# A change to a kernel

A Trainium2 kernel in raw Bass. Each change is traced through the code before it is run; then its result is given, and at the end why.

## The inputs

From the reference program:

~~~python
D_MODEL = 2048
BATCH = 1
SEQ = 256
DEPTH = 1
POOL_WINDOWS = (2, 4, 8, 16)
POOL_GROUPS = 4
POOL_GROUP_DIM = D_MODEL // 16
POOL_WIDTH = POOL_GROUPS * POOL_GROUP_DIM
GDN_HEAD_DIM = 128
GDN_HEADS = (3 * D_MODEL // 8) // GDN_HEAD_DIM
GDN_WIDTH = GDN_HEADS * GDN_HEAD_DIM
GDN_CONV = 4
GDN_CHUNK = 64
LRU_BLOCK_DIM = 128
LRU_WIDTH = D_MODEL - POOL_WIDTH - GDN_WIDTH
LRU_BLOCKS = LRU_WIDTH // LRU_BLOCK_DIM
LRU_CONV = 4
LRU_C = 8.0
IN_SIZES = (POOL_WIDTH, GDN_WIDTH, GDN_WIDTH, GDN_WIDTH, GDN_WIDTH, GDN_HEADS, GDN_HEADS, LRU_WIDTH, LRU_WIDTH)
IN_COLS = POOL_WIDTH + 4 * GDN_WIDTH + 2 * GDN_HEADS + 2 * LRU_WIDTH
D_FF = 3 * D_MODEL
FFN_CONV = 3
EPS = 1e-6
DEPTH_2 = 2
CHUNK = 64
Q_BLOCK = 128
N_BRANCH = 3
BRANCH_WIDTH = D_MODEL // 2
A_NOPE = 128
A_ROPE = 64
A_V = 128
A_HEADS = BRANCH_WIDTH // A_V
A_Q_RANK = D_MODEL // 4
A_KV_RANK = D_MODEL // 8
A_ROPE_THETA = 10000.0
B_DK = 64
B_DV = 128
B_HEADS = BRANCH_WIDTH // B_DV
B_ROT = B_DK // 4
def setup_inputs(seed=0):
    out = dict(first_inputs(seed))
    for name, value in second_inputs(seed + 1).items():
        if name != "x":
            out[name + "_2"] = value
    return out
def setup_inputs(seed=0):
    import zlib
    import numpy as np
    out = dict(_drawn_inputs(seed))
    spreads = {}
    factors = {'norm1_w': 3.225,
     'pool_b': 8.0,
     'gdn_norm_w': 5.776,
     'lru_conv_b': 2.809,
     'lru_ba': 8.0,
     'lru_bx': 8.0,
     'norm2_w': 3.378,
     'g_pre_2': 4.1,
     'a_g_cq_2': 8.0,
     'a_g_ckv_2': 8.0,
     'a_g_q_2': 8.0,
     'a_g_k_2': 8.0,
     'b_g_q_2': 8.0,
     'b_g_k_2': 8.0,
     'b_g_sub_2': 8.0,
     'c_g_q_2': 8.0,
     'c_g_k_2': 8.0,
     'c_rel_bias_2': 4.687}
    for name, (base, spread) in spreads.items():
        noise = np.random.default_rng([zlib.crc32(name.encode()), seed]).standard_normal(out[name].shape)
        drawn = base * np.exp(spread * noise) if base else spread * noise
        out[name] = jnp.asarray(drawn.astype(out[name].dtype))
    for name, factor in factors.items():
        out[name] = (out[name] * factor).astype(out[name].dtype)
    return out
~~~

## The kernel

This version passes the check below. Parts that the changes do not touch are left out, as marked.

~~~python
from contextlib import ExitStack
import concourse.bass as bass
import numpy as np
from concourse import mybir
F32 = mybir.dt.float32
F32R = mybir.dt.float32r
ALU = mybir.AluOpType
ACT = mybir.ActivationFunctionType
AXIS = mybir.AxisListType
LN_EXP = "natural_log_exp_and_others"
P = 128
SEQ = 256
D = 2048
KT = D // P
DFF = 3 * D
EPS = 1e-6
UNIT = KT * P
NEG = -1e30
POOL_WINDOWS = (2, 4, 8, 16)
GH = 6
GC = 64
NCHUNK = SEQ // GC
LB = 6
LRU_C = 8.0
MIX_POOL, MIX_GDN, MIX_LRU = 0, 4, 10
FT = DFF // P
THIRDS = FT // KT
NL = 2
NH = 8
B_GDN, B_POOL, B_LRU, B_WOUT, B_FFN = 0, 6, 7, 10, 14
FFN_BODIES = 12
N_FIRST = B_FFN + THIRDS * FFN_BODIES
V1 = {}
_at = 0
for _name, _n in (("norm1", KT), ("norm2", KT), ("final", KT), ("gdn_conv", GH * 3 * 4), ("gdn_norm", 1),
                  ("lru_conv", LB * 4), ("lru_cb", LB), ("lru_ba", LB), ("lru_bx", LB), ("lru_lam", LB),
                  ("pool_b", 4), ("pool_scale", 4), ("ffn_conv", FT * 3), ("dt_bias", 2 * GH), ("a_log", 2 * GH)):
    V1[_name] = (_at, _n)
    _at += _n
V1_COLS = _at
V2 = {}
_at = 0
for _name, _n in (("pre", KT), ("cq", 4), ("ckv", 2), ("aq_n", 1), ("aq_r", 1), ("ak_n", 1), ("ak_r", 1),
                  ("bq", 1), ("bk", 1), ("bsub", 1), ("cq_h", 1), ("ck_h", 1), ("lam", 4)):
# ... lines 45 to 51 stand in the diff
        super().__init__()
        self.nc = nc
    def __missing__(self, name):
        self[name] = self.nc.alloc_semaphore(name=name)
        return self[name]
    def release(self, keep):
        done = [name for name in self if name not in keep]
        self.nc.clear_and_free_semaphores([self.pop(name) for name in done])
        self.nc.all_engine_barrier()
def first_constants():
    t = np.arange(P)
    chunk = t // GC
    upto = ((t[:, None] <= t[None, :]) & (chunk[:, None] == chunk[None, :])).astype(np.float32)
    levels = []
    for b in (1, 2, 4, 8, 16, 32):
        pair = t // (2 * b)
        low = ((pair[:, None] == pair[None, :]) & ((t // b)[:, None] % 2 == 1) & ((t // b)[None, :] % 2 == 0))
        levels.append((low.T if b == 1 else low).astype(np.float32))
    return np.concatenate([upto] + levels, 1)
def shared_constants():
    t = np.arange(P)
    return np.concatenate([np.eye(P, dtype=np.float32), np.ones((P, P), np.float32),
                           (t[:, None] // 64 == t[None, :] // 64).astype(np.float32)], 1)
def pool_counts():
    pos = np.arange(SEQ)
    inv = np.stack([1.0 / np.minimum(pos + 1, w) for w in POOL_WINDOWS]).astype(np.float32)
    return np.ascontiguousarray(np.broadcast_to(inv[None], (P, 4, SEQ)))
def build_program(nc, t, out):
    with ExitStack() as ctx:
        S = Semaphores(nc)
        def sb(name, cols, dtype=F32, scope=ctx):
            shape = [P] + (cols if isinstance(cols, list) else [cols])
            return scope.enter_context(nc.sbuf_tensor(name, shape, dtype))
        def at_least(eng, name, value):
            if isinstance(value, int) and value <= 0:
                return
            eng.wait_ge(S[name], value)
        raw = sb("raw", [4, UNIT])
        w_hi = sb("w_hi", [2, UNIT], F32R)
        w_lo = sb("w_lo", [2, UNIT], F32R)
        x = sb("x", [KT, SEQ])
        h = sb("h", [KT, 2 * SEQ], F32R)
        shared = sb("shared", 3 * P)
        ident, ones, ones64 = shared[:, 0:P], shared[:, P:2 * P], shared[:, 2 * P:3 * P]
        eps = sb("eps", 1)
        sqx = sb("sqx", [2, 2 * SEQ])
        rn = sb("rn", SEQ)
        tn = sb("tn", [2, 2 * SEQ])
        bank = [ctx.enter_context(nc.psum_tensor(f"bank{i}", [P, 512], F32)) for i in range(2)]
        m = [ctx.enter_context(nc.psum_tensor(f"m{i}", [P, 512], F32)) for i in range(6)]
        def load_unit(sp, n, b, src, cols=UNIT):
            at_least(sp, "lo_done", 8 * n + 2 * b - 6)
            sp.dma_start(raw[:, b, 0:cols], src).then_inc(S[f"raw_full{b}"], 16)
        def parts(cols):
            at = first_tiles(cols // P) * P
# ... lines 107 to 116 stand in the diff
            dve.wait_ge(S["hi_done"], 8 * n + 2 * b + k + 1)
            dve.tensor_tensor(w_lo[:, b % 2, c], raw[:, b, c], w_hi[:, b % 2, c].bitcast(F32),
                              ALU.subtract).then_inc(S["lo_done"], 1)
        def split_lo(dve, n, b, cols=UNIT):
            for k in range(2):
                split_lo_part(dve, n, b, k, cols)
        def wide_tile(pe, o, b, k, act, start, stop):
            c = slice(k * P, (k + 1) * P)
            pe.matmul(o[:, :], w_hi[:, b % 2, c], act, start=start, stop=False)
            return pe.matmul(o[:, SEQ:2 * SEQ], w_lo[:, b % 2, c], act[:, 0:SEQ], start=False, stop=stop)
        def unit(pe, n, b, act_of, o, tiles=KT, start=True, stop=True, ready=None):
            pe.wait_ge(S["lo_done"], 8 * n + 2 * b + 1)
            for k in range(tiles):
                if k == first_tiles(tiles):
                    pe.wait_ge(S["lo_done"], 8 * n + 2 * b + 2)
# ... lines 132 to 143 stand in the diff
            total = sum(nt for _, _, nt in outs)
            pe.wait_ge(S["lo_done"], 8 * n + 2 * b + 1)
            for o, t0, nt in outs:
                for k in range(t0, t0 + nt):
                    if k == first_tiles(total):
                        pe.wait_ge(S["lo_done"], 8 * n + 2 * b + 2)
                    act = act_of(k)
                    c = slice(k * P, (k + 1) * P)
# ... lines 152 to 157 stand in the diff
        def halves(o):
            return o[:, :].rearrange("p (v s) -> p s v", v=2)
        def gather(dve, n, b, out):
            dve.wait_ge(S["unit_done"], 4 * n + b + 1)
            dve.tensor_reduce(out, halves(bank[b % 2]), AXIS.X, ALU.add).then_inc(S[f"bank{b % 2}"], 1)
        def add_to_x(dve, n, b, ft, T):
            o = bank[b % 2]
            dve.wait_ge(S["unit_done"], 4 * n + b + 1)
            dve.tensor_tensor(x[:, ft, :], x[:, ft, :], o[:, SEQ:2 * SEQ].unsqueeze(1), ALU.add).then_inc(S["x_half"], 1)
            dve.wait_ge(S["x_half"], T + 1)
            dve.tensor_tensor(x[:, ft, :], x[:, ft, :], o[:, 0:SEQ].unsqueeze(1), ALU.add).then_inc(S[f"bank{b % 2}"], 1)
        def norm_act(act, nn, arrived=None):
            for c in range(8):
                if arrived is not None:
                    arrived(c)
                at_least(act, "norm_mm", 8 * nn + c - 1)
                act.activation(sqx[:, c % 2, :], x[:, 2 * c:2 * c + 2, :], ACT.Square).then_inc(S["norm_sq"], 1)
            act.wait_ge(S["norm_mm"], 8 * nn + 8)
            act.activation(rn[:, :], m[0][:, 0:SEQ], ACT.Ln, bias=eps[:, 0:1], scale=1.0 / D).then_inc(S["norm_r"], 1)
            act.wait_ge(S["norm_r"], 2 * nn + 1)
            act.activation(rn[:, :], rn[:, :], ACT.Exp, scale=-0.5).then_inc(S["norm_r"], 1)
        def norm_pe(pe, nn):
            for c in range(8):
                pe.wait_ge(S["norm_sq"], 8 * nn + c + 1)
                mm = pe.matmul(m[0][:, 0:SEQ], ones, sqx[:, c % 2, 0:SEQ], start=c == 0, stop=False)
                if c == 0:
                    mm.then_inc(S["tile_mm"], 1)
                pe.matmul(m[0][:, 0:SEQ], ones, sqx[:, c % 2, SEQ:2 * SEQ], start=False,
                          stop=c == 7).then_inc(S["norm_mm"], 1)
        def square_tile(act, T, k, b, gain=None):
            act.wait_ge(S["tile_mm"], T)
            act.activation(sqx[:, b % 2, 0:SEQ].unsqueeze(1), x[:, k, :], ACT.Square).then_inc(S["tile_sq"], 1)
            if gain is not None:
                act.activation(sqx[:, b % 2, SEQ:2 * SEQ].unsqueeze(1), x[:, k, :], ACT.Square, scale=gain).then_inc(S["tile_sq2"], 1)
        def sum_tile(pe, T, b, start, stop, width=SEQ, T2=None):
            pe.wait_ge(S["tile_sq"], T + 1)
            if T2 is not None:
                pe.wait_ge(S["tile_sq2"], T2 + 1)
            pe.matmul(m[0][:, 0:width], ones, sqx[:, b % 2, 0:width], start=start, stop=stop).then_inc(S["tile_mm"], 1)
        def factor_act(act, r, T, out):
            act.wait_ge(S["tile_mm"], T + 1)
            act.activation(out, m[0][:, 0:SEQ], ACT.Ln, bias=eps[:, 0:1], scale=1.0 / D).then_inc(S["norm_r"], 1)
            act.wait_ge(S["norm_r"], r + 1)
            act.activation(out, out, ACT.Exp, scale=-0.5).then_inc(S["norm_r"], 1)
        def norm_split_act(act, ns):
            for c in range(8):
                act.wait_ge(S["norm_t"], 16 * ns + 2 * c + 2)
                act.activation(h[:, 2 * c:2 * c + 2, 0:SEQ],
                               tn[:, c % 2, :].rearrange("p (k s) -> p k s", k=2), ACT.Copy).then_inc(S["norm_hi"], 1)
        def norm_split_dve(dve, r, ns, w):
            dve.wait_ge(S["norm_r"], r)
            for c in range(9):
                if c < 8:
                    at_least(dve, "norm_hi", 8 * ns + c - 1)
                    at_least(dve, "norm_lo", 8 * ns + c - 1)
                    for k in range(2):
                        dve.scalar_tensor_tensor(tn[:, c % 2, k * SEQ:(k + 1) * SEQ], x[:, 2 * c + k, :],
                                                 w[:, 2 * c + k:2 * c + k + 1], rn[:, :], ALU.mult,
                                                 ALU.mult).then_inc(S["norm_t"], 1)
                if c:
                    dve.wait_ge(S["norm_hi"], 8 * ns + c)
                    dve.wait_ge(S["norm_t"], 16 * ns + 2 * c)
                    pair = slice(2 * c - 2, 2 * c)
                    dve.tensor_tensor(h[:, pair, SEQ:2 * SEQ],
                                      tn[:, (c - 1) % 2, :].rearrange("p (k s) -> p k s", k=2),
                                      h[:, pair, 0:SEQ].bitcast(F32), ALU.subtract).then_inc(S["norm_lo"], 1)
        def normed(pe, ns):
            def ready(k):
                if k % 2 == 0:
                    pe.wait_ge(S["norm_lo"], 8 * ns + k // 2 + 1)
            return ready
        first_block(nc, t, ctx, S, locals())
        S.release(STREAM_SEMAPHORES)
        hybrid_layers(nc, t, out, ctx, S, locals())
def first_block(nc, t, ctx, S, g):
    sb, at_least = g["sb"], g["at_least"]
    load_unit, split_hi, split_lo, split_lo_part, unit, unit_tiles, of, gather, add_to_x = (
        g[k] for k in ("load_unit", "split_hi", "split_lo", "split_lo_part", "unit", "unit_tiles", "of", "gather", "add_to_x"))
    x, h, ident, ones, eps = (g[k] for k in ("x", "h", "ident", "ones", "eps"))
    bank, m, shared = g["bank"], g["m"], g["shared"]
# ... lines 238 to 241 left out
    with ExitStack() as scope:
        def buf(name, cols, dtype=F32):
            return sb(name, cols, dtype, scope)
# ... lines 245 to 249 left out
        def vec(name, k=None, n=1):
            a, cols = V1[name]
            return v1[:, a:a + cols] if k is None else v1[:, bass.ds(a + k, n)]
# ... lines 253 to 289 left out
        pd, py = sig, pre
# ... lines 291 to 310 left out
        def _(pool):
# ... lines 312 to 335 left out
            for i in range(LB // 2):
                at_least(pool, "gate_mm", 2 * i)
# ... lines 338 to 341 left out
        def _(act):
# ... lines 343 to 348 left out
            split_hi(act, 0, 0)
# ... lines 350 to 357 left out
            def take(i, b):
                act.wait_ge(S[f"bank{b % 2}"], 2 * i + b // 2 + 1)
                at_least(act, ("k_normed", "k_normed", "kv_tr")[b], i)
# ... lines 361 to 372 left out
            def head_side(i):
                def side(k):
                    if k == 0:
                        split_hi(act, i, 1)
                        sigmoid(i - 1, 3)
                    elif k == 1:
                        take(i, 0)
                        split_hi(act, i, 2)
                        activate(i, 0)
                        take(i, 1)
                        split_hi(act, i, 3)
                    elif k == 2:
                        activate(i, 1)
                        take(i, 2)
                        split_hi(act, i + 1, 0)
# ... lines 388 to 393 left out
            def pool_side(k):
                if k == 0:
                    split_hi(act, B_POOL, 1)
                    sigmoid(GH - 1, 3)
                elif k == 1:
                    split_hi(act, B_POOL, 2)
                    split_hi(act, B_POOL, 3)
                elif k == 2:
                    split_hi(act, B_POOL + 1, 0)
            def mix(j, side):
# ... lines 404 to 414 left out
                for k, (src, col) in enumerate(((0, egd), (0, bexpg), (2, beta))):
# ... lines 416 to 434 left out
            for b in range(3):
                if b < 2:
                    split_hi(act, 0, b + 1)
                take(0, b)
                activate(0, b)
                if b == 1:
                    split_hi(act, 0, 3)
# ... lines 442 to 446 left out
            split_hi(act, 1, 0)
# ... lines 448 to 479 left out
            def blocks(i, mix):
                n = B_LRU + i
                for s in range(2):
                    blk = 2 * i + s
                    split_hi(act, n, 2 * s + 1)
# ... lines 485 to 488 left out
                    at_least(act, "lru_b", i - 1)
                    act.activation(conv_of[i][:, s, :], pu[:, PADW:], ACT.Identity, bias=vec("lru_cb", blk),
                                   scale=vec("lru_conv", blk * 4 + 3)).then_inc(S["ltap0"], 1)
                    if s == 0:
                        split_hi(act, n, 2)
# ... lines 494 to 496 left out
                    if s == 1:
                        split_hi(act, n + 1, 0)
# ... lines 499 to 511 left out
            with act.Fori(0, 4) as i:
                for b in range(4):
                    split_hi(act, B_WOUT + i + (b + 1) // 4, (b + 1) % 4)
# ... lines 515 to 518 left out
            def ffn_third(third, last):
                n0 = B_FFN + third * FFN_BODIES
                with act.Fori(0, 8) as i:
                    n = n0 + i
                    for s in range(2):
                        pair = third * 16 + 2 * i + s
                        split_hi(act, n, 2 * s + 1)
# ... lines 526 to 531 left out
                        if s == 0:
                            split_hi(act, n, 2)
                        else:
                            split_hi(act, n + 1, 0)
                        act.wait_ge(S[f"ff_prod{s}"], third * 8 + i + 1)
                        act.wait_ge(S["unit_done"], 4 * n0)
                        act.activation(mixed[:, bass.ds(2 * i + s, 1), 0:SEQ], fp[:, s, :].unsqueeze(1),
                                       ACT.Copy).then_inc(S[f"ff_hi{s}"], 1)
                with act.Fori(0, 4) as i:
                    n = n0 + 8 + i
                    for b in range(4):
                        split_hi(act, n + (b + 1) // 4, (b + 1) % 4)
                        if last:
# ... lines 545 to 550 left out
        def _(dve):
# ... lines 552 to 557 left out
            def collect(i, b):
                at_least(dve, "silu", 4 * i + b - 3)
# ... lines 560 to 570 left out
            def gate_columns(j):
                at_least(dve, "grow", j)
# ... lines 573 to 632 left out
            def pool_in(b):
                at_least(dve, "pool_d", b)
# ... lines 635 to 660 left out
            def mix(j, side):
# ... lines 662 to 718 left out
                at_least(dve, "mix_hi", j)
# ... lines 720 to 812 left out
            def recur(i):
                dve.wait_ge(S["lru_b"], i + 1)
                at_least(dve, "mix_hi", GH + 4 + i)
# ... lines 816 to 824 left out
            def blocks(i, mix):
                n = B_LRU + i
                for s in range(2):
# ... lines 828 to 832 left out
                    at_least(dve, "lconv", 3 * blk)
# ... lines 834 to 850 left out
                    at_least(dve, "lru_y", i)
# ... lines 852 to 865 left out
            with dve.Fori(0, THIRDS) as third:
                n0 = B_FFN + third * FFN_BODIES
                with dve.Fori(0, 8) as i:
                    n = n0 + i
# ... lines 870 to 894 left out
                with dve.Fori(0, 4) as i:
                    n = n0 + 8 + i
# ... lines 897 to 900 left out
        def _(pe):
# ... lines 902 to 905 left out
            def free(n, b):
                at_least(pe, f"bank{b % 2}", 2 * n + b // 2)
# ... lines 908 to 917 left out
            def mix(j, fill):
                pe.wait_ge(S["qk_sq"], j + 1)
                at_least(pe, "xm", 5 * j)
# ... lines 921 to 923 left out
                at_least(pe, "vn", 4 * j)
# ... lines 925 to 932 left out
                at_least(pe, "wu_sb", j)
# ... lines 934 to 938 left out
                at_least(pe, "oy", j)
# ... lines 940 to 948 left out
                at_least(pe, "oln", j)
# ... lines 950 to 954 left out
                for lev in range(5):
                    k = 5 * j + lev
                    at_least(pe, "tu", k)
# ... lines 958 to 1002 left out
            for tok in range(2):
                o = m[1][:, 12 * tok:12 * tok + 12]
                for k in range(KT):
# ... lines 1006 to 1009 left out
                    last = pe.matmul(o, a_hi, ab_lo[:, k, :], start=False, stop=k == KT - 1)
            last.then_inc(S["ab_mm"], 1)
# ... lines 1012 to 1021 left out
            def pooled():
                pe.wait_ge(S["pool_w_in"], 16)
                pe.wait_ge(S["oss"], GH)
                for b in range(4):
                    pe.wait_ge(S["pool_d"], b + 1)
                    at_least(pe, "pool_y", b - 1)
                    pe.matmul(m[b % 2][:, 0:SEQ], pool_w[:, b, :], pd[:, b, :], start=True, stop=True).then_inc(S["pool_mm"], 1)
            def gates(i):
# ... lines 1030 to 1032 left out
                at_least(pe, "lru_ge", 4 * i)
# ... lines 1034 to 1064 left out
            def ffn_third(third, last):
                n0 = B_FFN + third * FFN_BODIES
                with pe.Fori(0, 8) as i:
                    n = n0 + i
# ... lines 1069 to 1073 left out
                if last:
                    pe.wait_ge(S["ff_prod1"], third * 8 + 8)
                    pe.wait_ge(S["ff_lo"], third * 16 + 16)
                    way_out(n0 + 8, True, 0, KT, 2 * SEQ)
                    with pe.Fori(1, 4) as i:
                        way_out(n0 + 8 + i, False, i, KT, 2 * SEQ)
                    last_sum(KT, 2 * SEQ)
                    return
                with pe.Fori(0, 4) as i:
                    n = n0 + 8 + i
# ... lines 1084 to 1092 left out
L_PRE, L_A, L_B, L_C, L_OUT, L_BODIES = 0, 2, 6, 22, 46, 50
L_COMB = (14, 30, 38)
F_PRE, F_A, F_COMB_A, F_B, F_COMB_B, F_C, F_COMB_C, F_OUT, F_ALL = 0, 6, 14, 30, 62, 78, 110, 126, 142
HALF, UQ = 8 * P, 12 * P
# ... lines 1097 to 1124 left out
def hybrid_layers(nc, t, out, ctx, S, g):
    sb, at_least = g["sb"], g["at_least"]
    load_unit, split_hi, split_lo, unit, unit_pieces, of, halves, gather, add_to_x = (
        g[k] for k in ("load_unit", "split_hi", "split_lo", "unit", "unit_pieces", "of", "halves", "gather", "add_to_x"))
# ... lines 1129 to 1132 left out
    with ExitStack() as scope:
        def buf(name, cols, dtype=F32):
            return sb(name, cols, dtype, scope)
# ... lines 1136 to 1161 left out
        def vec(l, name, n=None):
            a, cols = V2[name]
            return v2[:, bass.ds(l * V2_COLS + V2_AT + a, n or cols)]
# ... lines 1165 to 1217 left out
        def _(sp):
# ... lines 1219 to 1221 left out
            with sp.Fori(0, NL) as l:
# ... lines 1223 to 1225 left out
                for b in range(4):
                    if b < 2:
                        load_unit(sp, n + 1, b, t["w2"][l, 4 + b, :, :])
                    else:
                        load_unit(sp, n + 1, b, t["w_kr"][l, b - 2, :, :], HALF)
                with sp.Fori(0, NH // 2) as i:
                    for b in range(2):
                        load_unit(sp, n + L_A + i, b, t["w2"][l, F_A + 2 * i + b, :, :])
                    load_unit(sp, n + L_A + i, 2, t["w_uq"][l, i, :, :], UQ)
                    load_unit(sp, n + L_A + i, 3, t["w_ukv"][l, i, :, :], HALF)
                for l_head, f_head, br, f_comb in ((L_B, F_B, BR_A, F_COMB_A), (L_C, F_C, BR_B, F_COMB_B), (None, None, BR_C, F_COMB_C)):
# ... lines 1237 to 1240 left out
                    with sp.Fori(0, 8) as i:
                        for s in range(2):
                            load_unit(sp, n + L_COMB[br] + i, 2 * s, t["w2"][l, f_comb + 2 * i + s, :, :])
                            load_unit(sp, n + L_COMB[br] + i, 2 * s + 1, t["w_br"][l, br * KT + 2 * i + s, :, :], HALF)
                with sp.Fori(0, 4) as i:
                    for b in range(4):
                        load_unit(sp, n + L_OUT + i, b, t["w2"][l, F_OUT + 4 * i + b, :, :])
# ... lines 1248 to 1250 left out
            sp.wait_ge(S["raw_full0"], 16 * (N_FIRST + NL * L_BODIES + 1))
# ... lines 1252 to 1254 left out
        def _(pool):
# ... lines 1256 to 1261 left out
            with pool.Fori(0, NL) as l:
                def gated(T, e, last):
                    pool.wait_ge(S["z_sig"], T + 1)
                    at_least(pool, "o_gated", last)
# ... lines 1266 to 1279 left out
        def _(act):
# ... lines 1281 to 1296 left out
                act.wait_ge(S["h_ss"], T)
                act.activation(sq[:, k, :], src, ACT.Square).then_inc(S["h_sq"], 1)
            def norm(br, T, B=None):
                act.wait_ge(S["h_ss"], T + 1)
                act.wait_ge(S["qk_n"], 2 * T)
                if br == BR_B:
                    act.wait_ge(S["b_rope"], 3 * B)
                act.activation(rs, m[0][:, :].rearrange("p (k s) -> p k s", k=2), ACT.Ln, bias=eps[:, 0:1],
                               scale=1.0 / (64 if br == BR_B else P)).then_inc(S["h_ln"], 1)
                act.wait_ge(S["h_ln"], T + 1)
                act.activation(rs, rs, ACT.Exp, scale=-0.5).then_inc(S["h_rs"], 1)
            def v_copy(T, V, src, dst):
                act.wait_ge(S["v_tr"], V + 1)
                act.wait_ge(S["o_mm"], T)
                act.activation(dst, src, ACT.Copy).then_inc(S["v_tok"], 1)
            def exponentials(br, T, B):
                for c in range(2 if br == BR_B else 1):
                    act.wait_ge(S[f"neg_max{c}"], (B if c else T) + 1)
                    for k, (a, b) in enumerate(((0, P), (P, 3 * P))):
                        act.activation(sc[:, c, a:b], sc[:, c, a:b], ACT.Exp, bias=stat[:, 0, 2 * c + k:2 * c + k + 1],
                                       accum_out=stat[:, 1, 2 * c + k:2 * c + k + 1]).then_inc(S[f"prob{c}"], 1)
            def p_copy(T):
                act.wait_ge(S["p_tr"], T + 1)
                act.wait_ge(S["o_mm"], T)
                act.activation(p_t[:, :], m[5][:, 0:3 * P], ACT.Copy).then_inc(S["p_t"], 1)
            def out_squares(T, B):
                act.wait_ge(S["o_mm"], T + 1)
                act.wait_ge(S["b_ss"], B)
                act.activation(osq, m[2][:, 0:SEQ], ACT.Square).then_inc(S["b_sq"], 1)
            def out_norm(B):
                act.wait_ge(S["b_ss"], B + 1)
                act.wait_ge(S["b_on"], B)
                act.activation(ors, m[1][:, 0:SEQ], ACT.Ln, bias=eps[:, 0:1], scale=1.0 / P).then_inc(S["b_ln"], 1)
                act.wait_ge(S["b_ln"], B + 1)
                act.activation(ors, ors, ACT.Exp, scale=-0.5).then_inc(S["b_rs"], 1)
            def out_hi(T, slot):
                act.wait_ge(S["o_gated"], T + 1)
                act.activation(mid[:, slot, 0:SEQ], oy[:, :].unsqueeze(1), ACT.Copy).then_inc(S["hi_out"], 1)
            def pair_hooks(l, j, k):
                T, pair = head_no(l, BR_A, 2 * j), l * (NH // 2) + j
                if k == 0:
                    norm(BR_A, T)
                    for b in range(2):
                        act.wait_ge(S[f"bank{b}"], 2 * base(l) + 2 * (L_A + j) + 2)
                    squares(T + 1, 0, pre[:, 1, :])
                    squares(T + 1, 1, pre[:, 4, :])
                elif k == 1:
                    norm(BR_A, T + 1)
                    v_copy(T, v_no(l, BR_A, j), m[4][:, :].rearrange("p (e s) -> p e s", e=2), v_tok[:, :, :])
                    exponentials(BR_A, T, None)
                elif k == 2:
                    p_copy(T)
                    exponentials(BR_A, T + 1, None)
                else:
                    p_copy(T + 1)
            def pair_tail(l, j, k):
                if k == 0:
                    out_hi(head_no(l, BR_A, 2 * j), place(BR_A, 2 * j))
                elif k == 1:
                    out_hi(head_no(l, BR_A, 2 * j + 1), place(BR_A, 2 * j + 1))
            def head_hooks(l, br, j, k):
                T, B = head_no(l, br, j), b_no(l, j)
                if k == 0:
                    norm(br, T, B)
                elif k == 1:
                    z_sigmoid(T, 0)
                elif k == 2:
                    v_copy(T, v_no(l, br, j), m[0][:, 0:SEQ], v_tok[:, 0, :])
                    exponentials(br, T, B)
            def head_tail(l, br, j, k):
                T, B = head_no(l, br, j), b_no(l, j)
                if k == 0:
                    p_copy(T)
                elif k == 1 and br == BR_B:
                    out_squares(T, B)
                elif k == 2 and br == BR_B:
                    out_norm(B)
                elif k == 3:
                    out_hi(T, place(br, j))
            def pair_body(l, i, hooks):
# ... lines 1377 to 1383 stand in the diff
                    if b == 3:
                        act.wait_ge(S["qr_ss"], pair + 1)
                        act.activation(ors, m[1][:, SEQ:2 * SEQ], ACT.Ln, bias=eps[:, 0:1], scale=1.0 / 64).then_inc(S["qr_ln"], 1)
                        act.wait_ge(S["qr_ln"], pair + 1)
                        act.activation(ors, ors, ACT.Exp, scale=-0.5).then_inc(S["qr_rs"], 1)
                    if b < 2:
                        emptied(n, b)
                        z_take(b)
                        continue
                    act.wait_ge(S["unit_done"], 4 * n + b + 1)
                    if b == 2:
                        act.wait_ge(S["qk_n"], 2 * T)
                        act.activation(pre[:, 2, :], m[1][:, 0:SEQ], ACT.Copy).then_inc(S["qr_pre"], 1)
                        act.activation(osq, m[1][:, 0:SEQ], ACT.Square).then_inc(S["qr_sq"], 1)
                        squares(T, 0, bank[0][:, 0:SEQ])
                        act.activation(pre[:, 0:2, :], bank[0][:, :].rearrange("p (k s) -> p k s", k=2), ACT.Copy).then_inc(S["bank0"], 1)
                    else:
                        squares(T, 1, bank[1][:, 0:SEQ])
                        act.wait_ge(S["v_tr"], v_no(l, BR_A, i))
                        act.activation(pre[:, 3:5, :], bank[1][:, :].rearrange("p (k s) -> p k s", k=2), ACT.Copy).then_inc(S["k_pre"], 1)
# ... lines 1404 to 1411 stand in the diff
                        squares(T, b, pre[:, 3 * b, :])
                    elif b == 3:
                        emptied(n, b)
                        z_take(0)
            def comb_body(l, br, i, hooks, split_y=False):
                n = base(l) + L_COMB[br] + i
                for b in range(4):
                    split_hi(act, n + (b + 1) // 4, (b + 1) % 4, (HALF, UNIT)[b % 2])
                    hooks(b)
                    if b % 2 == 0:
                        emptied(n, b)
                        act.activation(sg[:, b // 2, :], sg[:, b // 2, :], ACT.Sigmoid).then_inc(S["gate"], 1)
                if split_y:
                    act.wait_ge(S["y_done"], l * 2 * KT + KT + 2 * i + 2)
                    act.activation(mid[:, bass.ds(2 * i + 8, 2), 0:SEQ], y[:, bass.ds(2 * i, 2), :], ACT.Copy).then_inc(S["y_hi"], 1)
            with act.Fori(0, NL) as l:
                n0 = base(l)
                act.preload_act_table_set(LN_EXP)
                norm_split_act(act, l + 2)
                act.wait_ge(S["lam_ss"], l + 1)
# ... lines 1432 to 1438 stand in the diff
                        act.wait_ge(S["bank1"], 2 * base(l) + 4)
                        for a, b in ((0, 4), (4, 6), (6, 7)):
                            act.activation(y[:, 8 + a:8 + b, :], y[:, a:b, :], ACT.Square).then_inc(S["lat_sq"], 1)
                    elif k == 1:
                        act.wait_ge(S["lat_ss"], l + 1)
                        for k, (src, width) in enumerate(((m[0][:, 0:SEQ], 4 * P), (m[0][:, SEQ:2 * SEQ], 2 * P), (m[1][:, 0:SEQ], 64))):
                            act.activation(lat_rs[:, k, :], src, ACT.Ln, bias=eps[:, 0:1], scale=1.0 / width).then_inc(S["lat_ln"], 1)
                        act.wait_ge(S["lat_ln"], 3 * l + 3)
                        act.activation(lat_rs[:, :, :], lat_rs[:, :, :], ACT.Exp, scale=-0.5).then_inc(S["lat_rs"], 1)
                        act.wait_ge(S["lat_n"], 7 * l + 7)
                        act.activation(mid[:, LAT:LAT + 6, 0:SEQ], y[:, 8:14, :], ACT.Copy).then_inc(S["lat_hi"], 1)
                walk(act, l, pair_body, head_body, comb_body, latents, pair_hooks, pair_tail, head_hooks, head_tail)
                act.wait_ge(S["y_done"], (l + 1) * 2 * KT)
                for c in range(2):
# ... lines 1453 to 1459 stand in the diff
        @block.vector
        def _(dve):
            dve.wait_ge(S["v2_in"], 16)
            dve.tensor_tensor(vec(0, "pre"), vec(0, "pre"), v2[:, 0:KT], ALU.mult).then_inc(S["pre_gain"], 1)
            dve.wait_ge(S["norm_r"], 6)
            dve.scalar_tensor_tensor(rn[:, :], m[0][:, SEQ:2 * SEQ], 1.0 / D, r1, ALU.mult, ALU.mult).then_inc(S["final_ms"], 1)
            dve.wait_ge(S["final_ms"], 1)
            dve.tensor_tensor(rn[:, :], rn[:, :], r1, ALU.mult).then_inc(S["final_ms"], 1)
            dve.wait_ge(S["norm_r"], 8)
            dve.tensor_tensor(rn[:, :], rn[:, :], r1, ALU.mult).then_inc(S["norm_r"], 1)
            dve.wait_ge(S["pre_gain"], 1)
            def z_one(T, e):
                dve.wait_ge(S["z_e"], T + 1)
                dve.tensor_scalar(sig[:, e, :], sig[:, e, :], 1e18, 1.0, ALU.min, ALU.add).then_inc(S["z_1p"], 1)
            def norm(l, br, T, B, e):
                dve.wait_ge(S["h_rs"], T + 1)
                dve.wait_ge(S["score0"], T)
                gk = vec(l, ("ak_n", "bk", "ck_h")[br])
                gi = (0, 2, 3)[br]
                q_dst, k_dst = (rope[:, 0, :], rope[:, 1, :]) if br == BR_B else (qk[:, 3, :], qk[:, 2, :])
                dve.scalar_tensor_tensor(q_dst, pre[:, e, :], gq[:, gi:gi + 1], rs[:, 0, :], ALU.mult, ALU.mult).then_inc(S["qk_n"], 1)
                dve.scalar_tensor_tensor(k_dst, pre[:, 3 + e, :], gk, rs[:, 1, :], ALU.mult, ALU.mult).then_inc(S["qk_n"], 1)
            def rotate(T, B):
                dve.wait_ge(S["b_rot"], B + 1)
                dve.wait_ge(S["score1"], B)
                dve.wait_ge(S["qk_n"], 2 * T + 2)
                dve.tensor_tensor(rs, m[1][:, :].rearrange("p (k s) -> p k s", k=2),
                                  sin_b.unsqueeze(1).broadcast_to([P, 2, SEQ]), ALU.mult).then_inc(S["b_sin"], 1)
                dve.tensor_tensor(rope, rope, cos_b.unsqueeze(1).broadcast_to([P, 2, SEQ]), ALU.mult).then_inc(S["b_cos"], 1)
                dve.wait_ge(S["b_sin"], B + 1)
                dve.wait_ge(S["b_cos"], B + 1)
                for k, r in enumerate((slice(0, 64), slice(64, P))):
                    dve.tensor_tensor(qk[r, k, :], rope[r, 0, :], rs[r, 0, :], ALU.add).then_inc(S["b_rope"], 1)
                dve.tensor_tensor(qk[:, 2, :], rope[:, 1, :], rs[:, 1, :], ALU.add).then_inc(S["b_rope"], 1)
            def maxima(br, T, B):
                dve.wait_ge(S["p_tr"], T)
                for c in range(2 if br == BR_B else 1):
                    cnt = B if c else T
                    dve.wait_ge(S[f"score{c}"], cnt + 1)
                    if br == BR_C:
                        dve.wait_ge(S["bias_ok"], B + 1)
                    msk = bias_t if br == BR_C else mask
                    dve.memset(stat[:, 3, c:c + 1], 0.0)
                    for k, (a, b) in enumerate(((0, P), (P, 3 * P))):
                        ins = dve.tensor_tensor_reduce(sc[:, c, a:b], m[3 + c][:, a:b], msk[:, a:b], 1.0, -3.0e38, ALU.add,
                                                       ALU.max, stat[:, 2, 2 * c + k:2 * c + k + 1])
                        ins.then_inc(S[f"max{c}"], 1)
                    dve.wait_ge(S[f"max{c}"], 2 * cnt + 2)
                    dve.tensor_scalar(stat[:, 0, 2 * c:2 * c + 2], stat[:, 2, 2 * c:2 * c + 2], -1.0, None, ALU.mult).then_inc(S[f"neg_max{c}"], 1)
            def divide(br, T, B):
                dve.wait_ge(S["prob0"], 2 * T + 2)
                if br == BR_B:
                    dve.wait_ge(S["prob1"], 2 * B + 2)
                nstat = 4 if br == BR_B else 2
                dve.reciprocal(stat[:, 2, 0:nstat], stat[:, 1, 0:nstat]).then_inc(S["recip"], 1)
                dve.wait_ge(S["recip"], T + 1)
                if br == BR_B:
                    dve.tensor_scalar(stat[:, 2, 2:4], stat[:, 2, 2:4], lam[:, 4:5], None, ALU.mult).then_inc(S["b_lam"], 1)
                    dve.wait_ge(S["b_lam"], B + 1)
                for k, (a, b) in enumerate(((0, P), (P, 3 * P))):
                    dve.tensor_scalar(sc[:, 0, a:b], sc[:, 0, a:b], stat[:, 2, k:k + 1], None, ALU.mult).then_inc(S["p_norm"], 1)
                if br == BR_B:
                    dve.wait_ge(S["p_norm"], 2 * T + 2)
                    for k, (a, b) in enumerate(((0, P), (P, 3 * P))):
                        dve.scalar_tensor_tensor(sc[:, 0, a:b], sc[:, 1, a:b], stat[:, 2, 2 + k:3 + k], sc[:, 0, a:b],
                                                 ALU.mult, ALU.add).then_inc(S["b_diff"], 1)
            def gate_out(br, T, B, e):
                dve.wait_ge(S["o_mm"], T + 1)
                dve.wait_ge(S["lo_out"], T)
                dve.wait_ge(S["hi_out"], T)
                if br == BR_B:
                    dve.wait_ge(S["b_rs"], B + 1)
                    dve.scalar_tensor_tensor(oy[:, :], m[2][:, 0:SEQ], gq[:, 4:5], ors, ALU.mult, ALU.mult).then_inc(S["b_on"], 1)
                    dve.wait_ge(S["b_on"], B + 1)
                dve.wait_ge(S["z_silu"], T + 1)
                dve.tensor_tensor(oy[:, :], oy[:, :] if br == BR_B else m[2][:, 0:SEQ], zs[:, e, :], ALU.mult).then_inc(S["o_gated"], 1)
            def out_lo(T, slot):
                dve.wait_ge(S["hi_out"], T + 1)
                dve.wait_ge(S["o_gated"], T + 1)
                dve.tensor_tensor(mid[:, slot, SEQ:2 * SEQ], oy[:, :].unsqueeze(1), mid[:, slot, 0:SEQ].bitcast(F32),
                                  ALU.subtract).then_inc(S["lo_out"], 1)
            def pair_rope(pair):
# ... lines 1542 to 1546 left out
                for k, r in enumerate((slice(0, 64), slice(64, P))):
# ... lines 1548 to 1587 left out
            def pair_body(l, i, hooks):
                n, pair = base(l) + L_A + i, l * (NH // 2) + i
                for b in range(4):
                    split_lo(dve, n + (b + 1) // 4, (b + 1) % 4, {1: UQ, 2: HALF}.get(b, UNIT))
# ... lines 1592 to 1601 left out
            def head_body(l, br, i, hooks):
                n, T = base(l) + (L_B, L_C)[br - 1] + i, head_no(l, br, i)
                for b in range(4):
                    split_lo(dve, n + (b + 1) // 4, (b + 1) % 4)
                    hooks(b)
                    if b < 2:
                        dve.wait_ge(S["qk_n"], 2 * T - 2 if br == BR_B and isinstance(i, int) and i == 0 and b == 0 else 2 * T)
# ... lines 1609 to 1613 left out
            def comb_body(l, br, i, hooks, split_y=False):
                n = base(l) + L_COMB[br] + i
                for b in range(4):
                    split_lo(dve, n + (b + 1) // 4, (b + 1) % 4, (HALF, UNIT)[b % 2])
# ... lines 1618 to 1640 left out
            with dve.Fori(0, NL) as l:
                n0 = base(l)
                dve.wait_ge(S["const2_in"], 16)
                dve.wait_ge(S["lam0_in"], 16)
                for k, (name, scale) in enumerate((("aq_n", A_SCALE), ("aq_r", A_SCALE), ("bq", B_SCALE), ("cq_h", C_SCALE))):
# ... lines 1646 to 1655 left out
                for b in range(8):
                    split_lo(dve, n0 + (b + 1) // 4, (b + 1) % 4, {5: HALF, 6: HALF}.get(b, UNIT))
                    if b < 6:
                        gather(dve, n0 + b // 4, b % 4, y[:, b, :])
                dve.wait_ge(S["unit_done"], 4 * n0 + 8)
# ... lines 1661 to 1686 left out
                with dve.Fori(0, 4) as i:
                    n = n0 + L_OUT + i
# ... lines 1689 to 1694 left out
        def _(pe):
# ... lines 1696 to 1703 left out
            def score(br, T, B, e):
# ... lines 1705 to 1710 left out
                for c in range(2 if br == BR_B else 1):
                    q = qk[:, c if br == BR_B else 3, :]
                    for k, (a, b) in enumerate(((0, P), (P, 3 * P))):
# ... lines 1714 to 1819 left out
            with pe.Fori(0, NL) as l:
                n0 = base(l)
                pe.wait_ge(S["lam_p"], l + 1)
                pe.matmul(m[1][:, 0:2], ones64, lam[:, 0:2], start=True, stop=True).then_inc(S["lam_ss"], 1)
                for b in range(8):
                    n, bb = n0 + b // 4, b % 4
# ... lines 1826 to 1851 left out
                def way_out(i, first):
                    n = n0 + L_OUT + i
# ... lines 1854 to 1865 left out
def units(w, cols=P):
    k, n = w.shape
    return w.reshape(k // P, P, n // cols, cols).transpose(2, 1, 0, 3).reshape(n // cols, P, -1)
def first_layout(i):
# ... lines 1870 to 1874 left out
    def interleave(*ws):
        us = [units(w) for w in ws]
        return np.stack(us, 1).reshape(-1, P, UNIT)
# ... lines 1878 to 1898 left out
def layer_layout(i):
# ... lines 1900 to 1902 left out
    for l in range(NL):
        w = i["w_in_2"][l]
        cq, ckv, k_r, az, bq, bk, bv, bz, cqh, ck, cv, cz, gate = [w[:, a:b] for a, b in zip(cuts[:-1], cuts[1:])]
        def heads(*ws):
            return np.stack([units(a) for a in ws], 1).reshape(-1, P, UNIT)
# ... lines 1908 to 1929 left out
        near, last = GC - 1, rel.shape[1] - 1
        bias.append(cat([rel[:, np.clip(q - k[:, 0:P] + near, 0, last)], rel[:, np.clip(P + q - k + near, 0, last)]], 2))
# ... lines 1932 to 1949 left out
~~~

## The check

Each version is built for the chip and then run in the instruction-level simulator with its race detector on. The run must end, and the outputs must be finite and agree with the reference within bounds. A version can fail by a data race, a semaphore race, a deadlock, NaN or inf, wrong values, a read of memory that it has not written, or a refusal by the build. The simulator fills memory that was never written with NaN and refuses most reads of bytes that still belong to an earlier tile.

## Change 1, to the kernel above

~~~diff
--- before.py
+++ after.py
@@ -45,7 +45,7 @@
     V2[_name] = (_at, _n)
     _at += _n
 V2_COLS = _at
-STREAM_SEMAPHORES = ("raw_full0", "raw_full1", "raw_full2", "raw_full3", "hi_done", "lo_done", "unit_done",
+STREAM_SEMAPHORES = ("raw_full0", "raw_full1", "raw_full2", "raw_full3", "hi_done", "lo_done", "part_done", "unit_done",
                      "bank0", "bank1", "x_half", "norm_sq", "norm_mm", "tile_sq", "tile_sq2", "tile_mm", "norm_r", "norm_t", "norm_hi", "norm_lo")
 class Semaphores(dict):
     def __init__(self, nc):
@@ -107,10 +107,10 @@
             return slice(0, at), slice(at, cols)
         def first_tiles(tiles):
             return tiles * 3 // 8
-        def split_hi(act, n, b, cols=UNIT):
+        def split_hi(act, n, b, cols=UNIT, early=True):
             at_least(act, f"raw_full{b}", 16 * n + 16)
-            at_least(act, "unit_done", 4 * n + b - 1)
-            for c in parts(cols):
+            for k, c in enumerate(parts(cols)):
+                at_least(act, "part_done" if early and k == 0 else "unit_done", 4 * n + b - 1)
                 act.activation(w_hi[:, b % 2, c], raw[:, b, c], ACT.Copy).then_inc(S["hi_done"], 1)
         def split_lo_part(dve, n, b, k, cols=UNIT):
             c = parts(cols)[k]
@@ -132,12 +132,16 @@
                 if ready is not None:
                     ready(k)
                 last = wide_tile(pe, o, b, k, act_of(k), start and k == 0, stop and k == tiles - 1)
+                if k == first_tiles(tiles) - 1:
+                    last.then_inc(S["part_done"], 1)
             last.then_inc(S["unit_done"], 1)
         def unit_tiles(pe, n, b, act_of, o, k0, k1):
             for k in range(k0, k1):
                 if k in (0, first_tiles(KT)):
                     pe.wait_ge(S["lo_done"], 8 * n + 2 * b + (1 if k == 0 else 2))
                 last = wide_tile(pe, o, b, k, act_of(k), k == 0, k == KT - 1)
+                if k == first_tiles(KT) - 1:
+                    last.then_inc(S["part_done"], 1)
             if k1 == KT:
                 last.then_inc(S["unit_done"], 1)
         def unit_pieces(pe, n, b, act_of, outs):
@@ -152,6 +156,8 @@
                     pe.matmul(o, w_hi[:, b % 2, c], act[:, 0:SEQ], start=k == t0, stop=False)
                     pe.matmul(o, w_hi[:, b % 2, c], act[:, SEQ:2 * SEQ], start=False, stop=False)
                     last = pe.matmul(o, w_lo[:, b % 2, c], act[:, 0:SEQ], start=False, stop=k == t0 + nt - 1)
+                    if k == first_tiles(total) - 1:
+                        last.then_inc(S["part_done"], 1)
             last.then_inc(S["unit_done"], 1)
         def of(buf, base=0):
             return lambda k: buf[:, base + k, :]
@@ -1377,7 +1383,7 @@
                 n, pair = base(l) + L_A + i, l * (NH // 2) + i
                 T = head_no(l, BR_A, 2 * i)
                 for b in range(4):
-                    split_hi(act, n + (b + 1) // 4, (b + 1) % 4, {1: UQ, 2: HALF}.get(b, UNIT))
+                    split_hi(act, n + (b + 1) // 4, (b + 1) % 4, {1: UQ, 2: HALF}.get(b, UNIT), b in (1, 2))
                     hooks(b)
                     if b >= 2:
                         z_sigmoid(T + b - 2, b - 2)
@@ -1404,8 +1410,9 @@
                         act.activation(pre[:, 5:7, :], m[4][:, :].rearrange("p (k s) -> p k s", k=2), ACT.Copy).then_inc(S["bank1"], 1)
             def head_body(l, br, i, hooks):
                 n, T = base(l) + (L_B, L_C)[br - 1] + i, head_no(l, br, i)
+                after_small = isinstance(i, int) and i == 0
                 for b in range(4):
-                    split_hi(act, n + (b + 1) // 4, (b + 1) % 4)
+                    split_hi(act, n + (b + 1) // 4, (b + 1) % 4, early=not (after_small and b == 0))
                     hooks(b)
                     if b < 2:
                         emptied(n, b)
@@ -1432,7 +1439,7 @@
                 act.activation(lam[:, 2:4], m[1][:, 0:2], ACT.Exp).then_inc(S["lam_e"], 1)
                 for b in range(8):
                     cols = {5: HALF, 6: HALF}.get(b, UNIT)
-                    split_hi(act, n0 + (b + 1) // 4, (b + 1) % 4, cols)
+                    split_hi(act, n0 + (b + 1) // 4, (b + 1) % 4, cols, b < 7)
                 def latents(k):
                     if k == 0:
                         act.wait_ge(S["bank0"], 2 * base(l) + 4)
@@ -1453,7 +1460,7 @@
                     act.activation(mid[:, 4 * c:4 * c + 4, 0:SEQ], y[:, 8 + 4 * c:12 + 4 * c, :], ACT.Copy).then_inc(S["y_hi"], 1)
                 with act.Fori(0, 4) as i:
                     for b in range(4):
-                        split_hi(act, n0 + L_OUT + i + (b + 1) // 4, (b + 1) % 4)
+                        split_hi(act, n0 + L_OUT + i + (b + 1) // 4, (b + 1) % 4, early=b > 0)
                         emptied(n0 + L_OUT + i, b)
                         square_tile(act, (l + 2) * KT + 4 * i + b, bass.ds(4 * i + b, 1), b)
                 factor_act(act, 2 * l + 9, (l + 3) * KT, rn[:, :])
~~~

### Trace

1. The hunks, in order.
 - `STREAM_SEMAPHORES` gains `"part_done"`, so `release` keeps it.
 - `split_hi` gains `early=True`. The wait moves into the part loop: part 0 waits `part_done` (or `unit_done` if not early), part 1 waits `unit_done`, both to `4 * n + b - 1`. It touches `w_hi[:, b % 2, c]`.
 - `unit`, `unit_tiles` and `unit_pieces` increment `part_done` on the last matmul of tile `first_tiles(...) - 1`.
 - `pair_body` passes `b in (1, 2)`; `head_body` passes `not (after_small and b == 0)`; the layer's opening loop passes `b < 7`; the way-out loop passes `b > 0`.
 - No buffer, bank or shape changes.

2. The semaphore itself. `S["part_done"]` is made by `__missing__` in the first block and survives `S.release(STREAM_SEMAPHORES)`. Counts are absolute over the whole run, since the second block uses `base(l)` with the same `8 * n` and `4 * n` forms, so keeping it is needed and is done. Only PE increments it, in the three printed helpers. The PSUM and TensorE pages of the Trainium skill say that matmuls complete in program order, so count v means that units 0 to v-1 each finished their first part.

3. Is it incremented exactly once per unit? For 16 tiles `first_tiles` is 6, so k = 5; for `UQ`, 12 tiles, it is 4, so k = 3; for `HALF`, 8 tiles, it is 3, so k = 2. Each k is visited once. In `unit_tiles` the range may be cut anywhere, but k = 5 lies in exactly one piece. None of these k is the final tile, so `unit_done` lands on another matmul. In `unit_pieces` the increment sits inside `for k in range(t0, t0 + nt)`; with four pieces of two tiles, k = 2 opens the second piece and is still met. The `outs` lists are left out, but the printed wait `if k == first_tiles(total)` already needs ascending k for tiles beyond the first part. `way_out` bodies are left out; what helper they call cannot be read.

4. Basic hazard with equal sizes. Let u = 4n + b. Unit u shares its slot with u-2. Part 0 is columns 0 to 767 of 2048. ACT writes `w_hi` there after `part_done >= u - 1`, that is, units 0 to u-2 have run tiles 0 to 5. The increment is on `last`, which `wide_tile` returns as the `w_lo` matmul issued after the `w_hi` matmul of that tile, so both operands are finished with. For u = 0 and u = 1 the values are -1 and 0, and `at_least` returns. For u = 2 the wait is 1. For u = 30 it is 29, and u = 28's first six tiles are done. Part 1, columns 768 to 2047, still waits `unit_done`.

5. Does DVE still read the old `w_hi` bytes? Its subtraction for u-2 part 0 increments `lo_done`, and PE waited for `lo_done >= 8n + 2b + 1` of that unit before tile 0. So `part_done` carries that read's completion to ACT.

6. Is `w_lo` overwritten too soon? `split_lo_part` waits `hi_done >= 8 * n + 2 * b + k + 1`. Two increments per unit come from ACT, a strict FIFO, so part 0's count implies ACT passed its `part_done` wait, and the old `w_lo` part 0 was consumed. Part 1's count implies `unit_done`. The `raw` reload waits `8 * n + 2 * b - 6`, both low parts of unit (n-1, b), unchanged.

7. Mixed sizes are the risky case: a full unit's part 0 is six tiles, but a `HALF` predecessor has released only three and a `UQ` one only four. The needed rule is early = False whenever u is larger than u-2.
 - Opening bodies: units 0 to 5 full, 6 and 7 `HALF`. Units 6 and 7 follow full ones: three tiles lie inside six. Unit 8, split at b = 7, follows `HALF` unit 6; `b < 7` is False there.
 - Pair bodies: sizes are UNIT, UNIT, UQ, HALF. At b = 0 unit 1 follows a `HALF` (opening unit 7, or the previous pair's unit 3): not early. At b = 1, `UQ` after UNIT: early, four inside six. At b = 2, `HALF` after UNIT: early. At b = 3, the next unit 0 follows `UQ`: not early. All four match `b in (1, 2)`, including the last pair, which splits branch B's first unit.

8. Heads. Body 0 of branch B, b = 0, splits unit 1 after pair body 3's `HALF` unit 3. `early` is False only if `i` is a Python 0. Body 0 of branch C splits its unit 1 after a combination body's unit 3, `HALF`, with the same need. The `walk` that supplies `i` is left out. A printed DVE line, `isinstance(i, int) and i == 0 and b == 0`, shows that a literal first body is expected at least for branch B. Were `i` a register for branch C, tiles 3 to 5 of a live slot would be overwritten; the printed lines do not show such a call. Later bodies follow full heads, so early is right.

9. Combination bodies: sizes UNIT, HALF, UNIT, HALF. Even units follow full even units, odd `HALF` units follow either a head's full unit 3 or a `HALF`. Default early is sound. At b = 3 of the last trip the next unit 0 is full after full unit 2, both toward branch C's heads and toward the way out.

10. Way out: body 0's b = 0 splits unit 1 after a `HALF`; `early=b > 0` makes it False. b = 1 and 2 follow full units; b = 3 splits the next body's or next layer's unit 0 after full unit 2. The next layer's unit 1, split at b = 0 with early, follows way-out unit 3, which is full. In the first block the printed calls all use the default UNIT.

11. Can a cycle form? Part 0's wait is weaker than the old one as long as step 3 holds, and part 1's is the old wait placed one activation later. PE's part 0 of unit u-2 depends on low parts already issued. Nothing new points backwards.

12. Did other code lean on the old wait? On ACT, `split_hi` returns only after part 1's `unit_done` wait, so later activations see the same order. On DVE, `split_lo` finishes with part 1, which carries it too. Only first-block code between separate `split_lo_part` calls could differ, and those lines are left out.

13. Legality: the positional order `(act, n, b, cols, early)` fits every call; the extra wait takes a register expression as before; one more semaphore is added.

14. Weighing. Each size increase visible in the printed loops is matched by an early = False. The riskiest access is ACT's six-tile part 0 write over a slot whose last unit was `HALF`; in the heads it is closed by `early=not (after_small and b == 0)`, given a literal first body. The remaining doubt is the unseen `walk` and `way_out`; should either go wrong, a race on `w_hi` would come first, or a hang for a missing increment. The forecast is a pass.

Verdict before the run: it passes the check (chance of passing: 87 in 100).

### Result

The version passed the check.

## Why change 1 passed

A near version failed with a data race:

~~~text
RaceCondition: Single-core race (core 0)
WRITE(w_hi) without proper synchronization with prior op READ(w_hi) which is PE instruction #7141, but this WRITE is only synchronized with PE instructions through #7140.
Prior Instruction I-10441 :  PE Matmult wait:S[lo_done]>=R[PE_tmp_10438] out=[dt.float32@bank0_set:[[512, 128], [1, 512]]] in=[dt.float32r@h_set+1536:[[8192, 128], [1, 512]], dt.float32r@w_hi_set+384:[[4096, 128], [1, 128]]] start_tensor_calc=False stop_tensor_calc=False tile_size=(128, 128) tile_position=(0, 0) 
[cut]
~~~

From that version to this one:

~~~diff
--- before.py
+++ after.py
@@ -1440,5 +1440,5 @@
                 for b in range(8):
                     cols = {5: HALF, 6: HALF}.get(b, UNIT)
-                    split_hi(act, n0 + (b + 1) // 4, (b + 1) % 4, cols)
+                    split_hi(act, n0 + (b + 1) // 4, (b + 1) % 4, cols, b < 7)
                 def latents(k):
                     if k == 0:
~~~

The weakest place is a full unit split into a slot whose previous unit was `HALF`. `first_tiles` gives 6 for 16 tiles and 3 for 8, so ACT's first part writes columns 0 to 767 while `part_done` from the `HALF` unit frees only columns 0 to 383. In the opening loop, b = 7 splits unit 8 after `HALF` unit 6; `b < 7` makes `early` False there, so part 0 waits `unit_done`.

The near version lacks that argument. Its message names the unprotected read, PE #7141, with `w_hi_set+384`, slot 0 column 384, and `h_set+1536`, which is 3 × 512: tile 3, the first of the second part. It writes `bank0` and waits `lo_done`, while the write is ordered only through #7140, likely the `w_lo` matmul of tile 2 that increments `part_done`. The writer is not named; ACT's part 0 of unit 8 is likely, since adding `b < 7` to that call is the only difference.

The rule comes from the code and the message: the early count must cover every column the next part overwrites. The Trainium skill's TensorE page, by which matmuls complete in order, lets `part_done` cover the earlier tiles. The kernel before the change was protected by `unit_done` ahead of both parts.

On a chip. No chip run of this version is shown, and a pass in the simulator leaves that open.

The trace in hindsight. Step 7 decided it: it compared three freed tiles with six overwritten and found "Unit 8, split at b = 7, follows `HALF` unit 6; `b < 7` is False there", exactly the read the near version loses. Steps 3, 8, 12 and 14 rested partly on left-out lines: `way_out`, `walk` and the first-block code around `split_lo_part`. The pass settles for the simulator that `part_done` is counted as needed and that the first head bodies are protected. Step 14 ranked the six-tile write over a `HALF` slot as riskiest and argued it closed in the heads; the same size change in the opening loop is the one a run has shown to fail. No run of the head variant without its flag is shown.

To carry over. When a full-buffer wait is split into an early wait on part of a slot, compare at each change of unit size the columns the early count frees with the columns the next part writes, and keep the full wait wherever the latter is larger.
